# A change to a kernel

A Trainium2 kernel in Tile. Each change is traced through the code before it is run; then its result is given, and at the end why.

## The inputs

From the reference program:

~~~python
D_MODEL = 2048
BATCH = 1
SEQ = 512
DEPTH = 1
PLE_DIM = 256
SG_HEADS = 4
SG_HEAD_DIM = 128
SG_WIDTH = SG_HEADS * SG_HEAD_DIM
SG_CHUNK = 128
SC_GROUPS = 4
SC_GROUP_DIM = 128
SC_WIDTH = SC_GROUPS * SC_GROUP_DIM
SC_KERNEL = 3
GDN_HEADS = 8
GDN_HEAD_DIM = 128
GDN_WIDTH = GDN_HEADS * GDN_HEAD_DIM
GDN_CONV = 4
GDN_CHUNK = 64
MIX_WIDTH = SG_WIDTH + SC_WIDTH + GDN_WIDTH
D_FF = 4 * D_MODEL
EPS = 1e-6
IN_SIZES = (2 * SG_WIDTH, 3 * SC_WIDTH, 3 * GDN_WIDTH, GDN_WIDTH, GDN_HEADS, GDN_HEADS)
IN_COLS = int(sum(IN_SIZES))
IN_SPLITS = [int(s) for s in np.cumsum(IN_SIZES)[:-1]]
kernel_name = "hybrid_sgu_shortconv_gdn_block"
_first_inputs = setup_inputs
_narrow_inputs = setup_inputs
~~~

The reference program's inputs, by name, type and shape:

~~~text
x: float32 [1, 512, 2048]
p: float32 [1, 1, 512, 256]
norm_mix: float32 [1, 2048]
w_in: float32 [1, 2048, 6672]
sg_ln_g: float32 [1, 512]
sg_ln_b: float32 [1, 512]
sg_w: float32 [1, 4, 128, 128]
sg_b: float32 [1, 4, 128]
sc_conv: float32 [1, 3, 512]
gdn_conv: float32 [1, 4, 3072]
gdn_a_log: float32 [1, 8]
gdn_dt_bias: float32 [1, 8]
gdn_norm: float32 [1, 128]
out_norm_a: float32 [1, 512]
out_norm_b: float32 [1, 512]
w_o: float32 [1, 2048, 2048]
norm_ffn: float32 [1, 2048]
w_ff1: float32 [1, 2048, 8192]
w_ff2: float32 [1, 8192, 2048]
norm_ple: float32 [1, 2048]
w_ple_gate: float32 [1, 2048, 2048]
w_ple_proj: float32 [1, 256, 2048]
norm_final: float32 [2048]
~~~

## The kernel

This version passes the check below. Parts that the changes do not touch are left out, as marked.

~~~python
from contextlib import ExitStack
import numpy as np
import concourse.bass as bass
import concourse.tile as tile
from concourse import mybir
from concourse.masks import make_identity
from concourse._compat import with_exitstack
F32 = mybir.dt.float32
F32R = mybir.dt.float32r
BF16 = mybir.dt.bfloat16
U8 = mybir.dt.uint8
AF = mybir.ActivationFunctionType
ALU = mybir.AluOpType
AX = mybir.AxisListType
PSUM = bass.MemoryType.PSUM
P = 128
S = 512
NT = S // P
D = 2048
KD = D // P
DFF = 8192
H = 8
EPS = 1e-6
SG0, SC0, QKV0, Z0, AB0 = 0, 1024, 2560, 5632, 6656
NLEV = 7
WAIT = 16
# ... lines 27 to 35 stand in the diff
    j = np.arange(P)[None, :]
    low = np.zeros((P, P), np.float32)
    for l in range(NLEV):
        b = 1 << l
        low[((i // (2 * b)) == (j // (2 * b))) & ((i & b) != 0) & ((j & b) == 0)] = l + 1
    return low
@with_exitstack
def hybrid_block(ctx: ExitStack, tc: tile.TileContext, x, p, norm_mix, w_in, sg_ln_g, sg_ln_b, sg_w,
                 sg_b, sc_conv, gdn_conv, gdn_a_log, gdn_dt_bias, gdn_norm, out_norm_a, out_norm_b,
                 w_o, norm_ffn, w_ff1, w_ff2, norm_ple, w_ple_gate, w_ple_proj, norm_final,
                 lev_masks, out):
    nc = tc.nc
    x, p = x[0], p[0, 0]
    norm_mix, w_in, sg_ln_g, sg_ln_b, sg_w, sg_b = (a[0] for a in (norm_mix, w_in, sg_ln_g, sg_ln_b, sg_w, sg_b))
    sc_conv, gdn_conv = sc_conv[0], gdn_conv[0]
    w_o, w_ff1, w_ff2, w_ple_gate, w_ple_proj = (a[0] for a in (w_o, w_ff1, w_ff2, w_ple_gate, w_ple_proj))
    out = out[0]
    const = ctx.enter_context(tc.tile_pool(name="const", bufs=1))
# ... lines 54 to 60 stand in the diff
    sgctx = ExitStack()
    uvp = sgctx.enter_context(tc.tile_pool(name="uvp", bufs=1))
    uvg = uvp.tile([P, NT, 1024], F32, name="uvg")
    xctx = ExitStack()
    xp = xctx.enter_context(tc.tile_pool(name="xp", bufs=1))
    xt = [xp.tile([P, D], F32, name=f"x{tt}") for tt in range(NT)]
    gm = xp.tile([P, D], F32, name="gm")
    junk = xp.tile([P, D], BF16, name="junk")
    rh, rl = (r2.tile([P, KD, 256], F32R, name="r2") for _ in range(2))
    first = [(512, 240), (AB0, 16)]
    raw0 = uvg.rearrange("q a (b c) -> q (a b) c", c=256)
    nc.sync.dma_start(gm[:1], norm_mix.unsqueeze(0))
    for tt in range(NT):
        nc.sync.dma_start(xt[tt], x[tt * P:(tt + 1) * P])
        ks = slice(4 * tt, 4 * tt + 4)
        o = 0
        for c0, c in first:
            nc.sync.dma_start(raw0[:, ks, o:o + c],
                              w_in[4 * tt * P:(4 * tt + 4) * P, c0:c0 + c].rearrange("(a q) c -> q a c", q=P))
            o += c
    ident = const.tile([P, P], F32, name="ident")
    make_identity(nc, ident)
# ... lines 83 to 93 left out
    nc.scalar.activation(warm, eps, AF.Square)
# ... lines 95 to 104 left out
    for nm, src in (("gcw", gdn_conv.rearrange("j (g q) -> (j g) q", q=P)),
                    ("scw", sc_conv.rearrange("j (g q) -> (j g) q", q=P)),
                    ("ona", out_norm_a.rearrange("o (g q) -> (o g) q", q=P)),
                    ("onb", out_norm_b.rearrange("o (g q) -> (o g) q", q=P)),
                    ("gno", gdn_norm), ("sgb", sg_b)):
        n = src.shape[0]
        nc.scalar.dma_start(rows[r0:r0 + n], src)
        cols[nm] = (r0, n)
        r0 += n
    nrows = r0
    rows2 = gs.tile([2 * KD, P], F32, name="rows2")
    for i, src in enumerate((norm_ffn, norm_ple)):
        nc.scalar.dma_start(rows2[i * KD:(i + 1) * KD], src.rearrange("o (g q) -> (o g) q", q=P))
    alog = gs.tile([P, H], F32, name="alog")
    nc.scalar.dma_start(alog, gdn_a_log.broadcast_to([P, H]))
    dtb = gs.tile([P, H], F32, name="dtb")
    nc.scalar.dma_start(dtb, gdn_dt_bias.broadcast_to([P, H]))
    def rstd(dst, ssq, n, count):
        ms = small.tile([P, n], F32, name="rs_ms")
        nc.vector.tensor_scalar(ms, ssq, 1.0 / count, EPS, ALU.mult, ALU.add)
        nc.gpsimd.tensor_tensor(dst, ms, mhalf[:, :n], ALU.pow)
    def bc(ap, n):
# ... lines 127 to 152 stand in the diff
        o = 0
        for c0, c in segs:
            parts.append((lambda v, o=o, c=c: v[:, :, o:o + c],
                          wdram[k0 * P:(k0 + kc) * P, c0:c0 + c].rearrange("(a q) c -> q a c", q=P)))
            o += c
        return parts
    ahead = [0]
    bg = []
    def later(gen, wait=PUMP):
        bg.append([gen, wait])
    def step(entry):
        try:
            entry[1] = next(entry[0]) or PUMP
        except StopIteration:
            bg.remove(entry)
    def pump():
        for entry in list(bg):
            step(entry)
    def drain():
        while bg:
            pump()
    def tick():
        for entry in list(bg):
# ... lines 176 to 179 left out
        nc.tensor.matmul(ps, ah, bh, start=start, stop=False)
        nc.tensor.matmul(ps, ah, bl, start=False, stop=False)
        nc.tensor.matmul(ps, al, bh, start=False, stop=stop)
    def split(dh, dl, src, scale=None):
        if scale is None:
            nc.scalar.copy(dh, src)
            nc.vector.tensor_tensor(dl, src, dh.bitcast(F32), ALU.subtract)
        else:
            nc.scalar.activation(dh, src, AF.Copy, scale=scale)
            nc.vector.scalar_tensor_tensor(dl, src, scale, dh.bitcast(F32), ALU.mult, ALU.subtract)
    def transpose_split(pool, tag, src, th, tl, kt, tt):
        ps = pool.tile([P, 4, P], F32, name=tag)
        for q in range(4):
            nc.tensor.transpose(ps[:, q], src[:, q * P:(q + 1) * P], ident)
        split(th[:, kt:kt + 4, tt * P:(tt + 1) * P], tl[:, kt:kt + 4, tt * P:(tt + 1) * P], ps)
    pp = ctx
    pd = pp.enter_context(tc.tile_pool(name="pd", bufs=4, space=PSUM))
    pg = pp.enter_context(tc.tile_pool(name="pg", bufs=4, space=PSUM))
    XH = r1.tile([P, KD, S], F32R, name="XH")
    XL = r1.tile([P, KD, S], F32R, name="XL")
    def mix(k):
        return mixH[k // 8][:, k % 8], mixL[k // 8][:, k % 8]
    def token_major(wdram, segs, xh, xl, nk, psums, kc, order=None):
        n = sum(c for _, c in segs)
        order = order or range(0, nk, kc)
        for i, k0 in enumerate(order):
            wh, wl = wload((kc, n), seg_parts(wdram, segs, k0, kc))
            for a in range(kc):
                k = k0 + a
                for tt in range(NT):
                    ts = slice(tt * P, (tt + 1) * P)
                    mm3(psums[tt][:, :n], xh(k)[:, ts], xl(k)[:, ts], wh[:, a], wl[:, a],
                        i == 0 and a == 0, i == len(order) - 1 and a == kc - 1)
                    tick()
    def feature_major(src, nb, nk, kc, psums):
        for k0 in range(0, nk, kc):
            wh, wl = wload((kc, nb, P), src(k0, kc))
            for a in range(kc):
                k = k0 + a
                for b in range(nb):
                    ps = psums[b]
                    nc.tensor.matmul(ps, wh[:, a, b], XH[:, k], start=k == 0, stop=False)
                    nc.tensor.matmul(ps, wl[:, a, b], XH[:, k], start=False, stop=False)
                    nc.tensor.matmul(ps, wh[:, a, b], XL[:, k], start=False, stop=k == nk - 1)
                    tick()
    def col_blocks(w, cols):
        def src(k0, kc):
            return [(lambda v, b=b: v[:, :, b], w[k0 * P:(k0 + kc) * P, c:c + P].rearrange("(a q) c -> q a c", q=P))
                    for b, c in enumerate(cols)]
        return src
    ab = gs.tile([P, NT, 16], F32, name="ab")
    def gelu(tt, ps, segs):
        o = 0
        for c0, c in segs:
            nc.scalar.activation(uvg[:, tt, c0:c0 + c], ps[:, o:o + c], AF.Gelu_apprx_tanh)
            o += c
    for c in range(4):
        ps = pd.tile([P, 512], F32, name="d")
        nc.tensor.matmul(ps, ones[:1], gm[:1, c * 512:(c + 1) * 512], start=True, stop=True)
        nc.vector.tensor_copy(gm[:, c * 512:(c + 1) * 512], ps)
    for tt in range(NT):
        xv = xt[tt]
        ssq = small.tile([P, 1], F32, name="xssq")
        nc.scalar.activation(junk, xv, AF.Square, accum_out=ssq)
        rs = small.tile([P, 1], F32, name="xrs")
        rstd(rs, ssq, 1, D)
        for k in range(0, KD, 4):
            xs = xv[:, k * P:(k + 4) * P]
            nc.vector.scalar_tensor_tensor(xs, xs, rs, gm[:, k * P:(k + 4) * P], ALU.mult, ALU.mult)
        ks = slice(4 * tt, 4 * tt + 4)
        nc.scalar.copy(rh[:, ks], raw0[:, ks])
        nc.vector.tensor_tensor(rl[:, ks], raw0[:, ks], rh[:, ks].bitcast(F32), ALU.subtract)
        for k in range(0, KD, 4):
            transpose_split(pg, "g", xv[:, k * P:(k + 4) * P], XH, XL, k, tt)
    for tt in range(NT):
        ps = pd.tile([P, 512], F32, name="d")
        ts = slice(tt * P, (tt + 1) * P)
        for k in range(KD):
            mm3(ps[:, :256], XH[:, k, ts], XL[:, k, ts], rh[:, k], rl[:, k], k == 0, k == KD - 1)
# ... lines 259 to 261 left out
    ps = pg.tile([P, P], F32, name="g")
    nc.tensor.transpose(ps[:, :nrows], rows[:nrows], ident[:nrows, :nrows])
    ccol = gs.tile([P, P], F32, name="ccol")
    nc.vector.tensor_copy(ccol[:, :nrows], ps[:, :nrows])
    ps = pg.tile([P, P], F32, name="g")
    nc.tensor.transpose(ps[:, :2 * KD], rows2, ident[:2 * KD, :2 * KD])
    gcol = const.tile([P, 2 * KD], F32, name="gcol")
    nc.vector.tensor_copy(gcol, ps[:, :2 * KD])
    def cslice(nm):
        r0, n = cols[nm]
        return ccol[:, r0:r0 + n]
    ona, onb, gno, sgb = (cslice(nm) for nm in ("ona", "onb", "gno", "sgb"))
# ... lines 274 to 296 left out
    atd = [dram.tile([NT * (P + 1), P], F32, name=f"at{h}") for h in range(H)]
    td = [dram.tile([NT * (P + 1), P], F32, name=f"td{h}") for h in range(H)]
    nb = NT * P // BASE
    betad = dram.tile([S, H], F32, name="betad")
# ... lines 301 to 305 left out
    def prep():
        nc.vector.tensor_tensor(sp, av, mid(dtb, NT), ALU.add)
        nc.scalar.activation(t1, sp, AF.Abs)
        nc.scalar.activation(t1, t1, AF.Exp, scale=-1.0)
        nc.scalar.activation(t2, bv, AF.Exp, scale=-1.0)
        nc.scalar.activation(nea, alog, AF.Exp)
        nc.vector.tensor_scalar(t2, t2, 1.0, None, ALU.add)
# ... lines 313 to 315 left out
        nc.vector.tensor_scalar(t2, t1, 1.0, None, ALU.add)
        nc.scalar.activation(g, t2, AF.Ln)
        nc.vector.tensor_scalar(t2, t2, -1.0, None, ALU.add)
# ... lines 319 to 324 left out
        nc.vector.scalar_tensor_tensor(g, sp, 0.0, g, ALU.max, ALU.add)
        nc.vector.scalar_tensor_tensor(g, g, -1.0, mid(nea, NT), ALU.mult, ALU.mult)
        for _ in range(8):
            yield
        ps = pg.tile([P, 3, NT * H], F32, name="g")
# ... lines 330 to 335 left out
        nc.vector.tensor_tensor(gl, g, gh.bitcast(F32), ALU.subtract)
# ... lines 337 to 341 left out
        for h in range(H + 1):
            if h < H:
                gms[h] = [sg.tile([P, NT, P], F32R, name="gm" + nm, bufs=2) for nm in "hl"]
                for eng, t, v in zip((nc.gpsimd, nc.vector), gms[h], (gh, gl)):
                    eng.tensor_tensor(t, mid(triu, NT), bc(v[:, :, h].bitcast(F32), P), ALU.mult)
            if h:
                ps = pg.tile([P, NT, P], F32, name="g")
                for i, t in enumerate(gms[h - 1]):
# ... lines 350 to 354 left out
            yield
            if h % 2:
                yield
    sg = sgctx.enter_context(tc.tile_pool(name="sg", bufs=1))
    lng = sg.tile([P, 512], F32, name="lng")
    nc.scalar.dma_start(lng, sg_ln_g.unsqueeze(0).broadcast_to([P, 512]))
    lnb = sg.tile([P, 512], F32, name="lnb")
    nc.scalar.dma_start(lnb, sg_ln_b.unsqueeze(0).broadcast_to([P, 512]))
# ... lines 363 to 365 left out
    for h in range(4):
        nc.tensor.transpose(swps[:, h], sw[:, h], ident)
    swT = sg.tile([P, 4, P], F32, name="swT")
    nc.vector.tensor_tensor(swT, swps, mid(triu, 4), ALU.mult)
    mixH = [r2.tile([P, 8, S], F32R, name="r2")]
    mixL = [r2.tile([P, 8, S], F32R, name="r2")]
    vn = sg.tile([P, NT, 512], F32, name="vn")
    def ln():
        for tt in range(NT):
            v = uvg[:, tt, 512:].rearrange("q (h d) -> q h d", h=4)
            mu = sg.tile([P, 4], F32, name="mu", bufs=2)
            nc.vector.tensor_reduce(mu, v, AX.X, ALU.add)
            nc.vector.tensor_scalar(mu, mu, 1.0 / P, None, ALU.mult)
            vc = vn[:, tt].rearrange("q (h d) -> q h d", h=4)
            nc.vector.tensor_tensor(vc, v, bc(mu, P), ALU.subtract)
            sq = sg.tile([P, 4, P], F32, name="sgsq", bufs=2)
            nc.scalar.activation(sq, vc, AF.Square)
            var = sg.tile([P, 4], F32, name="var", bufs=2)
            nc.vector.tensor_reduce(var, sq, AX.X, ALU.add)
            rs = sg.tile([P, 4], F32, name="sgrs", bufs=2)
            rstd(rs, var, 4, P)
            nc.vector.tensor_tensor(vc, vc, bc(rs, P), ALU.mult)
            nc.vector.tensor_tensor(vn[:, tt], vn[:, tt], lng, ALU.mult)
            nc.vector.tensor_tensor(vn[:, tt], vn[:, tt], lnb, ALU.add)
            yield
            yield
            yield
# ... lines 393 to 399 stand in the diff
    drain()
# ... lines 401 to 407 stand in the diff
        yas = {}
        for i in range(4 + 3):
            if i < 4:
                hs = slice(i * P, (i + 1) * P)
                ps = pg.tile([P, NT, P], F32, name="g")
                nc.tensor.matmul(ps, swT[:, i], vn[:, :, hs], start=True, stop=True)
                ya = yas[i] = sg.tile([P, NT, P], F32, name="ya", bufs=4)
                nc.vector.scalar_tensor_tensor(ya, ps, sgb[:, i:i + 1], uvg[:, :, hs], ALU.add, ALU.mult)
                sq = sg.tile([P, 4, P], F32, name="sgsq", bufs=2)
                nc.scalar.activation(sq, ya, AF.Square)
                var = sg.tile([P, 4], F32, name="var", bufs=2)
                nc.vector.tensor_reduce(var, sq, AX.X, ALU.add)
                rs = sg.tile([P, 4], F32, name="sgrs", bufs=2)
                rstd(rs, var, 4, P)
                nc.vector.tensor_tensor(ya, ya, bc(rs, P), ALU.mult)
            if i >= 3:
                ps = pg.tile([P, NT, P], F32, name="g")
                for tt in range(NT):
                    nc.tensor.transpose(ps[:, tt], yas[i - 3][:, tt], ident)
                mh, ml = mix(i - 3)
                split(mh, ml, ps.rearrange("q a b -> q (a b)"), ona[:, i - 3:i - 2])
            yield
    mixd = [dram.tile([P, S], F32, name=f"mix{h}") for h in range(H)]
    gctx = ExitStack()
    if True:
        def conv(dst, src, taps, n, c):
            nc.scalar.activation(dst, src, AF.Copy, scale=taps[:, n - 1, c:c + 1])
            for j in range(1, n):
                nc.vector.scalar_tensor_tensor(dst[:, j:], src[:, :S - j], taps[:, n - 1 - j, c:c + 1], dst[:, j:],
                                               ALU.mult, ALU.add)
        def to_token(src):
            ps = pg.tile([P, NT, P], F32, name="g")
            for n in range(NT):
                nc.tensor.transpose(ps[:, n], src[:, n * P:(n + 1) * P], ident)
# ... lines 442 to 444 left out
        def ssq_of(src, nm, junk=None):
            r = gd.tile([P, NT], F32, name=nm, bufs=2)
            for n in range(NT):
                nc.scalar.activation(src[:, n] if junk is None else junk[:, n], src[:, n], AF.Square,
                                     accum_out=r[:, n:n + 1])
            return r
        def front(c, nm, ps):
            a = gd.tile([P, S], F32, name="f" + nm, bufs=1 if nm == "v" else 2)
            conv(a, ps, gcw, 4, c["h"] + {"q": 0, "k": 8, "v": 16}[nm])
            nc.scalar.activation(a, a, AF.Silu)
            c[nm] = a
        def gate_z(c, ps):
            c["z"] = gd.tile([P, S], F32, name="zs", bufs=2)
            nc.scalar.activation(c["z"], ps, AF.Silu)
        def gdn(c):
# ... lines 460 to 463 left out
            yield Y[0]
# ... lines 465 to 473 left out
            yield Y[1]
# ... lines 475 to 487 left out
            yield Y[2]
# ... lines 489 to 493 left out
            yield Y[3]
# ... lines 495 to 501 left out
            bd = blk[:]
            bd = bass.AP(tensor=bd.tensor, offset=bd.offset, ap=[list(bd.ap[0]), [BASE + 1, BASE]])
            nc.vector.tensor_scalar(rb, bd, EPS, None, ALU.add)
# ... lines 505 to 509 left out
            for j in range(BASE - 1):
                m = BASE - 1 - j
                pr = gd.tile([nb, BASE, BASE], F32, name="tbp", bufs=2)
                nc.gpsimd.tensor_tensor(pr[:, :m, :j + 1], blk[:, j, j + 1:].unsqueeze(2).broadcast_to([nb, m, j + 1]),
                                        tb[:, j, :j + 1].unsqueeze(1).broadcast_to([nb, m, j + 1]), ALU.mult)
                nc.gpsimd.tensor_tensor(tb[:, j + 1:, :j + 1], tb[:, j + 1:, :j + 1], pr[:, :m, :j + 1], ALU.add)
            nc.sync.dma_start(diag(td[h]), tb)
            while "v" not in f:
                yield 1
            yield Y[4]
# ... lines 520 to 522 left out
            yield WAIT
            while h and not done[h - 1]:
                yield 1
# ... lines 526 to 528 left out
            yield Y[5]
            nc.scalar.copy(U, back(T))
            for l in range(BASE.bit_length() - 1, NLEV):
                yield Y[6]
# ... lines 533 to 537 left out
                yield Y[7]
                ps = pg.tile([P, NT, P], F32, name="g")
                if l < NLEV - 1:
# ... lines 541 to 543 left out
                    yield Y[8]
                    nc.scalar.copy(U, back(T))
                else:
                    for n in range(NT):
                        nc.tensor.matmul(ps[:, n], pr[:, n], U[:, n], start=True, stop=True)
                    nc.scalar.copy(U[:P // 2, :, P // 2:], ps[:P // 2, :, P // 2:])
            o = gd.tile([P, NT, P], F32, name="o")
            st = None
            for n in range(NT):
                ks, qs = f["k"][:, n * P:(n + 1) * P], f["q"][:, n * P:(n + 1) * P]
                yield Y[9]
                if n:
                    ps = pg.tile([P, P], F32, name="g")
                    nc.tensor.matmul(ps, ks, st, start=True, stop=True)
                    w = gd.tile([P, P], F32, name="w")
                    nc.vector.scalar_tensor_tensor(w, ps, nber[:, n:n + 1], vb[:, n], ALU.mult, ALU.add)
                else:
                    w = vb[:, 0]
                if n:
                    yield Y[10]
# ... lines 564 to 566 left out
                nc.scalar.copy(vw, ps)
                if n < NT - 1:
                    vt = gd.tile([P, P], F32, name="vt")
                    nc.vector.tensor_scalar(vt, ps, etr[:, n:n + 1], None, ALU.mult)
                    yield Y[11]
# ... lines 572 to 574 left out
                    if n:
                        nc.vector.scalar_tensor_tensor(st2, st, el[:, n:n + 1], ps, ALU.mult, ALU.add)
                    else:
                        nc.vector.tensor_copy(st2, ps)
                if n:
                    ps = pg.tile([P, P], F32, name="g")
                    nc.tensor.matmul(ps, qs, st, start=True, stop=True)
                    nc.scalar.activation(o[:, n], ps, AF.Copy, scale=eg[:, n:n + 1])
                ps = pg.tile([P, P], F32, name="g")
                nc.tensor.matmul(ps, inT[:, n], vw, start=True, stop=True)
                if n:
                    nc.vector.tensor_tensor(o[:, n], o[:, n], ps, ALU.add)
# ... lines 587 to 590 left out
            oss = ssq_of(o, "oss", junk=gd.tile([P, NT, P], F32, name="pr"))
            cc = gd.tile([P, NT], F32, name="cc", bufs=2)
            nc.vector.tensor_tensor(cc, qrs, qrs, ALU.mult)
            nc.vector.tensor_tensor(cc, cc, oss, ALU.mult)
            ors = gd.tile([P, NT], F32, name="ors", bufs=2)
            rstd(ors, cc, NT, P)
            nc.vector.tensor_tensor(ors, ors, qrs, ALU.mult)
            nc.vector.tensor_tensor(o, o, bc(ors, P), ALU.mult)
            yield Y[12]
            ps = back(o)
            zs = f["z"]
            nc.vector.scalar_tensor_tensor(zs, ps.rearrange("q a b -> q (a b)"), gno, zs, ALU.mult, ALU.mult)
            nc.sync.dma_start(mixd[h], zs)
            done[h] = True
        done = [False] * H
        gd = None
        for h in range(H):
            c = {"h": h}
            ps = [pd.tile([P, S], F32, name="d") for _ in range(2)]
# ... lines 610 to 616 stand in the diff
                sct = tc.tile_pool(name="sct", bufs=1, side="right")
                sc = sct.__enter__()
                gd = gctx.enter_context(tc.tile_pool(name="gd", bufs=1))
            while h > 1 and not done[h - 2]:
                pump()
            front(c, "k", ps[0])
# ... lines 623 to 629 stand in the diff
            t = sc.tile([P, S], F32, name="st", bufs=2)
            nc.scalar.copy(t, ps[1])
            nc.vector.tensor_tensor(t, t, ps[2], ALU.mult)
            y = sc.tile([P, S], F32, name="sy")
            conv(y, t, scw, 3, gi)
            nc.vector.tensor_tensor(y, y, ps[0], ALU.mult)
            sq = sc.tile([P, S], F32, name="st", bufs=2)
            nc.scalar.activation(sq, y, AF.Square)
            for _ in range(4):
                yield
            sps = pg.tile([P, S], F32, name="g")
            nc.tensor.matmul(sps, ones, sq, start=True, stop=True)
            rs = sc.tile([P, S], F32, name="st", bufs=2)
            nc.scalar.activation(rs, sps, AF.Sqrt, bias=eps, scale=1.0 / P)
            nc.vector.reciprocal(rs, rs)
            nc.vector.tensor_tensor(y, y, rs, ALU.mult)
            mh, ml = mix(4 + gi)
            split(mh, ml, y, onb[:, gi:gi + 1])
        for gi in range(4):
            ps = [pd.tile([P, S], F32, name="d") for _ in range(3)]
            feature_major(col_blocks(w_in, [SC0 + 512 * i + gi * P for i in range(3)]), 3, KD, 2, ps)
            if gi == 1:
                drain()
                gctx.close()
                r2b = ctx.enter_context(tc.tile_pool(name="r2b", bufs=2))
                res = ctx.enter_context(tc.tile_pool(name="res", bufs=1))
# ... lines 656 to 662 stand in the diff
            next(gen)
            later(gen)
    hs = []
    def load_residual():
        yield from ()
        sct.__exit__(None, None, None)
        gsp.__exit__(None, None, None)
        hp = ctx.enter_context(tc.tile_pool(name="hp", bufs=1))
        for tt in range(NT):
            t = hp.tile([P, D], F32, name=f"h{tt}")
            nc.scalar.dma_start(t, x[tt * P:(tt + 1) * P])
            hs.append(t)
    def chain(*gens):
        for gen in gens:
            yield from gen
    last = bg.pop()
    later(chain(last[0], load_residual()), last[1])
    XH = r1.tile([P, KD, S], F32R, name="XH")
    XL = r1.tile([P, KD, S], F32R, name="XL")
    sets = [0]
    def banks(n=NT):
        pool, nm = ((pd, "d"), (pg, "g"))[sets[0] % 2]
        sets[0] += 1
        return [pool.tile([P, 512], F32, name=nm) for _ in range(n)], pool, nm
    def accumulate(tt, c, ps, scale=None):
        hc = hs[tt][:, c * 512:(c + 1) * 512]
        if scale is None:
            nc.vector.tensor_tensor(hc, hc, ps, ALU.add)
        else:
# ... lines 692 to 698 stand in the diff
        ps = pool.tile([P, S], F32, name=nm)
        for tt in range(NT):
# ... lines 701 to 721 stand in the diff
            nc.scalar.activation(ps[tt], hc, AF.Square, accum_out=ss[:, tt, c:c + 1])
        def rest():
            for j in (2 * c, 2 * c + 1):
                if g0 == 0 and j in FAST:
                    fast_tiles(j, pool, nm)
                    yield
                    yield
                else:
                    for k in (2 * j, 2 * j + 1):
                        plain_tile(k, pool, nm, g0)
                        yield
        later(rest())
    def rcols(ss, nm):
        s1 = res.tile([P, NT], F32, name=nm + "s")
        nc.vector.tensor_reduce(s1, ss, AX.X, ALU.add)
        r = res.tile([P, NT], F32, name=nm)
        rstd(r, s1, NT, D)
        return r
    ss = res.tile([P, NT, 4], F32, name="ss1")
    extra = {}
    for part in (1, 0):
# ... lines 743 to 749 stand in the diff
                for tt in range(NT):
# ... lines 751 to 770 stand in the diff
            for tt in range(NT):
                nc.tensor.transpose(ps[:, tt], ptok[:, tt], ident)
            split(pH[:, k], pL[:, k], ps.rearrange("q a b -> q (a b)"))
            yield
    ss2 = res.tile([P, NT, 4], F32, name="ss2")
    def pair_combos(v):
        b = v.rearrange("q (a b) -> q a b", b=P)
# ... lines 778 to 813 stand in the diff
                k = 2 * j + a
                for b, dst in ((0, ba), (1, bd)):
                    for h0, h1 in ((0, HS), (HS, S)) if i == 0 and a == 0 and b else ((0, S),):
                        nc.tensor.matmul(dst.rearrange("q a b -> q (a b)")[:, h0:h1], wh[:, a, b], XH[:, k, h0:h1],
                                         start=False, stop=False)
                    nc.tensor.matmul(dst, wl[:, a, b], XH[:, k], start=False, stop=False)
# ... lines 820 to 834 stand in the diff
              for t, o in ((hb[0], 0), (hb[0], 8), (hb[1], 0))]
    def up():
        for g in range(2 * NCH):
            yield from up_group(g, *((pg, "g") if g == 1 else (pd, "d")))
    def down(ch, c):
        ps, pool, nm = banks() if ch == NCH - 1 else ([pg.tile([P, 512], F32, name="g") for _ in range(NT)], pg, "g")
        for half in range(2):
            hh, hl = hidden[(2 * ch + half) % 3]
            k0 = 4 * ch + 2 * half
            wh, wl = wload((2, 512), seg_parts(w_ff2, [(c * 512, 512)], k0, 2))
            for a in range(2):
                for tt in range(NT):
                    ts = slice(tt * P, (tt + 1) * P)
                    mm3(ps[tt], hh[:, a, ts], hl[:, a, ts], wh[:, a], wl[:, a], not half and a == 0, half == 1 and a == 1)
                    tick()
            if half and ch < NCH - 1:
                for tt in range(NT):
                    accumulate(tt, c, ps[tt], rf)
# ... lines 853 to 869 stand in the diff
        for _ in down(NCH - 1, c):
            pass
        if c == 1:
            pk = r2b.tile([P, 8, S], F32R, name="r2")
            pH, pL = pk[:, 0:2], pk[:, 2:4]
            entry = bg.pop()
            later(chain(entry[0], load_p(pd, "d")), entry[1])
    rp = res.tile([P, NT], F32, name="rp")
    def scale_cols():
        s1 = res.tile([P, NT], F32, name="rps")
        nc.vector.tensor_reduce(s1, ss2, AX.X, ALU.add)
        rstd(rp, s1, NT, D)
        yield
    later(scale_cols())
    ss = res.tile([P, NT, 5], F32, name="ss3")
# ... lines 885 to 891 stand in the diff
        pj = pjs[:, (c0 // 512) % 2, tt, c0 % 512:c0 % 512 + n]
        hc = hs[tt][:, c0:c0 + n]
        nc.scalar.activation(ps[:, :n], ps[:, :n], AF.Sigmoid, scale=rp[:, tt:tt + 1])
        nc.vector.tensor_tensor(pj, pj, ps[:, :n], ALU.mult)
        nc.vector.tensor_tensor(hc, hc, pj, ALU.add)
        nc.scalar.activation(ps[:, :n], hc, AF.Square, accum_out=ss[:, tt, i:i + 1])
        nc.vector.tensor_tensor(hc, hc, gr[:, c0 % 512:c0 % 512 + n], ALU.mult)
    xh, xl = lambda k: XH[:, k], lambda k: XL[:, k]
    ple(0)
    ple(1)
    for c0, n, i in ((0, 512, 0), (512, 512, 1), (1024, 512, 2), (1536, 256, 3)):
        if i in (1, 2):
# ... lines 904 to 917 stand in the diff
        for k in range(KD):
            mm3(ps[tt][:, :256], xh(k)[:, ts], xl(k)[:, ts], rh[:, k], rl[:, k], k == 0, k == KD - 1)
        finish(tt, 1792, 256, 4, ps[tt], gr)
        s1 = small.tile([P, 1], F32, name="fs")
        nc.vector.tensor_reduce(s1, ss[:, tt], AX.X, ALU.add)
        rr = small.tile([P, 1], F32, name="fr")
        rstd(rr, s1, 1, D)
        ht = hs[tt]
        nc.scalar.activation(ht[:, :768], ht[:, :768], AF.Copy, scale=rr)
        nc.sync.dma_start(out[tt * P:(tt + 1) * P, :768], ht[:, :768])
        nc.vector.tensor_scalar(ht[:, 768:], ht[:, 768:], rr, None, ALU.mult)
        nc.scalar.dma_start(out[tt * P:(tt + 1) * P, 768:], ht[:, 768:])
_INS = ['x', 'p', 'norm_mix', 'w_in', 'sg_ln_g', 'sg_ln_b', 'sg_w', 'sg_b', 'sc_conv', 'gdn_conv',
        'gdn_a_log', 'gdn_dt_bias', 'gdn_norm', 'out_norm_a', 'out_norm_b', 'w_o', 'norm_ffn', 'w_ff1',
        'w_ff2', 'norm_ple', 'w_ple_gate', 'w_ple_proj', 'norm_final']
_OUTS = [((1, 512, 2048), 'float32')]
def kernel(**inputs):
    import concourse.bacc as bacc
    from concourse.bass_utils import run_bass_kernel_spmd
# ... lines 937 to 939 left out
    for name, a in named:
        arrays[f"in_{name}_dram"] = a
        args.append(nc.dram_tensor(f"in_{name}_dram", a.shape, mybir.dt.from_np(a.dtype), kind="ExternalInput").ap())
    for i, (shape, dtype) in enumerate(_OUTS):
        args.append(nc.dram_tensor(f"out_{i}_dram", shape, mybir.dt.from_np(np.dtype(dtype)), kind="ExternalOutput").ap())
# ... lines 945 to 948 left out
~~~

## The check

Each version is built for the chip and then run in the instruction-level simulator with its race detector on. The run must end, and the outputs must be finite and agree with the reference within bounds. A version can fail by a data race, a semaphore race, a deadlock, NaN or inf, wrong values, a read of memory that it has not written, or a refusal by the build. The simulator fills memory that was never written with NaN and refuses most reads of bytes that still belong to an earlier tile. Tile gives a tile its slot at its first write; tiles of one tag take their slots in the order in which the code first writes them, while other ready work may be reordered; a deadlock over slots is found when the kernel is built.

## Change 1, to the kernel above

~~~diff
--- before.py
+++ after.py
@@ -27,9 +27,16 @@
 Y = (13, 1, 3, 3, 9, 6, 4, 3, 3, 1, 3, 4, 12)
 BASE = 16
 PUMP = 3
+GLOW = ()
+ILOW = (1, 3, 5, 7)
+RING = 2816
+KC1 = 1
+KC2 = 2
+KC3 = 1
 HS = S // 2
-FAST = (0, 1, 2, 3, 4, 6)
-PLAIN = (5, 7)
+FAST = (0, 1, 2, 3, 4, 5, 6, 7)
+PLAIN = ()
+NXR = 8
 AHEAD1 = 200
 def block_levels():
     i = np.arange(P)[:, None]
@@ -54,7 +61,9 @@
     dram = ctx.enter_context(tc.tile_pool(name="dram", bufs=1, space=bass.MemoryType.DRAM))
     r1 = ctx.enter_context(tc.tile_pool(name="r1", bufs=1))
     r2 = ctx.enter_context(tc.tile_pool(name="r2", bufs=2))
-    wst = ctx.enter_context(tc.tile_pool(name="wst", bufs=3))
+    wst = ctx.enter_context(tc.tile_pool(name="wst", bufs=1))
+    ring = [wst.tile([P, RING], dt, name=nm) for nm, dt in (("wraw", F32), ("wh", F32R), ("wl", F32R))]
+    spot = [0]
     small = ctx.enter_context(tc.tile_pool(name="small", bufs=2))
     gsp = tc.tile_pool(name="gs", bufs=1, side="right")
     gs = gsp.__enter__()
@@ -127,26 +136,30 @@
         return ap.unsqueeze(2).broadcast_to([ap.shape[0], ap.shape[1], n])
     def mid(ap, n):
         return ap.unsqueeze(1).broadcast_to([ap.shape[0], n, ap.shape[1]])
-    def wload(shape, parts, dst=None, combine=None):
+    def place(n):
+        at = spot[0] if spot[0] + n <= RING else 0
+        spot[0] = at + n
+        return at
+    def wload(shape, parts, dst=None, combine=None, low=nc.vector):
         n = int(np.prod(shape))
+        at = place(n)
         def view(t):
-            t = t[:, :n]
+            t = t[:, at:at + n]
             if len(shape) == 1:
                 return t
             if len(shape) == 2:
                 return t.rearrange("q (a b) -> q a b", a=shape[0])
             return t.rearrange("q (a b c) -> q a b c", a=shape[0], b=shape[1])
-        raw = wst.tile([P, 1024], F32, name="wraw")
+        rv = view(ring[0])
         if dst is None:
-            dst = view(wst.tile([P, 1024], F32R, name="wh")), view(wst.tile([P, 1024], F32R, name="wl"))
-        rv = view(raw)
+            dst = view(ring[1]), view(ring[2])
         with tc.high_priority(offset=ahead[0]):
             for sel, src in parts:
                 nc.sync.dma_start(sel(rv), src)
             if combine:
                 combine(rv)
             nc.scalar.copy(dst[0], rv)
-            nc.vector.tensor_tensor(dst[1], rv, dst[0].bitcast(F32), ALU.subtract)
+            low.tensor_tensor(dst[1], rv, dst[0].bitcast(F32), ALU.subtract)
         return dst
     def seg_parts(wdram, segs, k0, kc):
         parts = []
@@ -393,7 +406,7 @@
     later(prep())
     ps = [pd.tile([P, 512], F32, name="d") for _ in range(NT)]
     segs = [(752, 272), (0, 120)]
-    token_major(w_in, segs, lambda k: XH[:, k], lambda k: XL[:, k], KD, ps, 2)
+    token_major(w_in, segs, lambda k: XH[:, k], lambda k: XL[:, k], KD, ps, KC1)
     for tt in range(NT):
         gelu(tt, ps[tt], segs)
     ahead[0] = 2000
@@ -401,7 +414,7 @@
     later(ln())
     ps = [pg.tile([P, 512], F32, name="g") for _ in range(NT)]
     segs = [(120, 392)]
-    token_major(w_in, segs, lambda k: XH[:, k], lambda k: XL[:, k], KD, ps, 2)
+    token_major(w_in, segs, lambda k: XH[:, k], lambda k: XL[:, k], KD, ps, KC1)
     for tt in range(NT):
         gelu(tt, ps[tt], segs)
     def sgu():
@@ -610,7 +623,7 @@
             if h == 0:
                 drain()
                 later(sgu())
-            feature_major(col_blocks(w_in, [QKV0 + 1024 + h * P, QKV0 + h * P]), 2, KD, 4, ps)
+            feature_major(col_blocks(w_in, [QKV0 + 1024 + h * P, QKV0 + h * P]), 2, KD, KC2, ps)
             if h == 0:
                 drain()
                 sgctx.close()
@@ -623,7 +636,7 @@
             front(c, "q", ps[1])
             later(gdn(c))
             ps = [pd.tile([P, S], F32, name="d") for _ in range(2)]
-            feature_major(col_blocks(w_in, [QKV0 + 2048 + h * P, Z0 + h * P]), 2, KD, 4, ps)
+            feature_major(col_blocks(w_in, [QKV0 + 2048 + h * P, Z0 + h * P]), 2, KD, KC2, ps)
             front(c, "v", ps[0])
             gate_z(c, ps[1])
         def short_conv(gi, ps):
@@ -656,7 +669,9 @@
                 mixH.append(r2b.tile([P, 8, S], F32R, name="r2"))
                 mixL.append(r2b.tile([P, 8, S], F32R, name="r2"))
                 for h in range(H):
-                    mt = res.tile([P, S], F32, name="xa" if h % 2 else "xs")
+                    if h % 2 == 0:
+                        mt2 = res.tile([P, 4, HS], F32, name="xs").rearrange("q (t a) b -> q t (a b)", t=2)
+                    mt = mt2[:, h % 2]
                     nc.sync.dma_start(mt, mixd[h])
                     split(*mix(8 + h), mt)
             gen = short_conv(gi, ps)
@@ -692,7 +707,7 @@
             nc.vector.scalar_tensor_tensor(hc, ps, scale[:, tt:tt + 1], hc, ALU.mult, ALU.add)
         return hc
     def grow(src, c):
-        t = res.tile([P, 512], F32, name="xs")
+        t = res.tile([P, 4, HS], F32, name="xs")[:, :2].rearrange("q a b -> q (a b)")
         nc.scalar.dma_start(t, src[:, c * 512:(c + 1) * 512].broadcast_to([P, 512]))
         return t
     def plain_tile(k, pool, nm, g0):
@@ -701,21 +716,37 @@
             nc.tensor.transpose(ps[:, tt * P:(tt + 1) * P], hs[tt][:, k * P:(k + 1) * P], ident)
         split(XH[:, k], XL[:, k], ps, gcol[:, g0 + k:g0 + k + 1])
     def fast_tiles(j, pool, nm):
-        xa = res.tile([P, 2, 2, HS], F32, name="xa")
-        for i in range(2):
-            k = 2 * j + i
-            ps = pool.tile([P, S], F32, name=nm)
+        ps = []
+        for k in (2 * j, 2 * j + 1):
+            t = pool.tile([P, S], F32, name=nm)
             for tt in range(NT):
-                nc.tensor.transpose(ps[:, tt * P:(tt + 1) * P], hs[tt][:, k * P:(k + 1) * P], ident)
-            nc.scalar.activation(xa[:, i], ps.rearrange("q (a b) -> q a b", a=2), AF.Copy, scale=gcol[:, k:k + 1])
-        xs = res.tile([P, 3, HS], F32, name="xs")
-        nc.vector.tensor_tensor(xs[:, 0], xa[:, 0, 1], xa[:, 1, 1], ALU.add)
-        nc.vector.tensor_tensor(xs[:, 1], xs[:, 0], xa[:, 0, 0], ALU.subtract)
-        nc.vector.tensor_tensor(xs[:, 2], xa[:, 1, 0], xs[:, 1], ALU.subtract)
-        nc.vector.tensor_tensor(xa[:, 0, 1], xa[:, 0, 0], xa[:, 0, 1], ALU.subtract)
-        ks = slice(2 * j, 2 * j + 2)
-        split(XH[:, ks], XL[:, ks], xa.rearrange("q a b c -> q a (b c)"))
-        split(*extra[j], xs)
+                nc.tensor.transpose(t[:, tt * P:(tt + 1) * P], hs[tt][:, k * P:(k + 1) * P], ident)
+            ps.append(t)
+        g = [gcol[:, k:k + 1] for k in (2 * j, 2 * j + 1)]
+        xs = res.tile([P, 4, HS], F32, name="xs")
+        lo, hi = slice(0, HS), slice(HS, S)
+        def fma(dst, i, half, other, op):
+            nc.vector.scalar_tensor_tensor(dst, ps[i][:, half], g[i], other, ALU.mult, op)
+        nc.scalar.activation(xs[:, 3], ps[0][:, hi], AF.Copy, scale=g[0])
+        fma(xs[:, 0], 1, hi, xs[:, 3], ALU.add)
+        fma(xs[:, 1], 0, lo, xs[:, 0], ALU.subtract)
+        fma(xs[:, 2], 1, lo, xs[:, 1], ALU.add)
+        fma(xs[:, 3], 0, lo, xs[:, 3], ALU.subtract)
+        k = 2 * j
+        split(XH[:, k, lo], XL[:, k, lo], ps[0][:, lo], g[0])
+        split(XH[:, k + 1], XL[:, k + 1], ps[1], g[1])
+        split(XH[:, k, hi], XL[:, k, hi], xs[:, 3])
+        for parts, low in zip(extra[j], (False, True)):
+            o = 0
+            for i, t in enumerate(parts):
+                n = t.shape[1]
+                if low:
+                    hi_ = high[i] if len(high) == len(parts) else high[0][:, o:o + n]
+                    nc.vector.tensor_tensor(t, xs[:, o:o + n], hi_.bitcast(F32), ALU.subtract)
+                else:
+                    nc.scalar.copy(t, xs[:, o:o + n])
+                o += n
+            high = parts
     def residual(c, ps, pool, nm, ss, g0, scale=None):
         for tt in range(NT):
             hc = accumulate(tt, c, ps[tt], scale)
@@ -743,7 +774,7 @@
         for c in range(4):
             ps, pool, nm = banks()
             token_major(w_o[part * 1024:(part + 1) * 1024], [(c * 512, 512)], lambda k: mix(8 * part + k)[0],
-                        lambda k: mix(8 * part + k)[1], 8, ps, 2)
+                        lambda k: mix(8 * part + k)[1], 8, ps, KC3)
             if part and c == 0:
                 drain()
             if part:
@@ -751,20 +782,28 @@
                     accumulate(tt, c, ps[tt])
                 if c == 3:
                     xb = [r2b.tile([P, 16, HS], F32R, name="r2") for _ in range(2)]
-                    for i in range(4):
-                        o = 6 * (i % 2)
-                        extra[FAST[i]] = xb[i // 2][:, o:o + 3], xb[i // 2][:, o + 3:o + 6]
-                    extra[FAST[4]] = xb[0][:, 12:15], xb[1][:, 12:15]
+                    xr = res.tile([P, NXR, HS], F32R, name="xr")
+                    three = [t[:, i:i + 3] for t in xb for i in range(0, 15, 3)] + [xr[:, i:i + 3] for i in range(0, NXR - 2, 3)]
+                    one = [xb[0][:, 15:], xb[1][:, 15:]] + [xr[:, i:i + 1] for i in range(NXR // 3 * 3, NXR)]
+                    for j in FAST[:5]:
+                        extra[j] = [three.pop(0)], [three.pop(0)]
+                    if len(three) > 1:
+                        extra[FAST[5]] = [three.pop(0)], [three.pop(0)]
+                    else:
+                        extra[FAST[5]] = [three.pop(0)], [one.pop(0) for _ in range(3)]
             else:
                 if c == 3:
                     hb = [r2.tile([P, 16, HS], F32R, name="r2") for _ in range(2)]
-                    extra[FAST[5]] = hb[1][:, 8:11], hb[1][:, 11:14]
+                    extra[FAST[6]] = [hb[1][:, 8:11]], [hb[1][:, 11:14]]
+                    one += [hb[1][:, 14:15], hb[1][:, 15:]]
+                    for j in FAST[7:]:
+                        extra[j] = [one.pop(0) for _ in range(3)], [one.pop(0) for _ in range(3)]
                 residual(c, ps, pool, nm, ss, 0)
     rf = rcols(ss, "rf")
     nc.vector.tensor_tensor(rf, rf, rf, ALU.mult)
     def load_p(pool, nm):
         for k in range(2):
-            ptok = res.tile([P, NT, P], F32, name="xa")
+            ptok = res.tile([P, 4, HS], F32, name="xs")[:, :2].rearrange("q a (b c) -> q (a b) c", b=2)
             nc.scalar.dma_start(ptok, p.rearrange("(a q) c -> q a c", q=P)[:, :, k * P:(k + 1) * P])
             yield 5
             ps = pool.tile([P, NT, P], F32, name=nm)
@@ -778,36 +817,51 @@
         nc.vector.tensor_tensor(b[:, 4:6], b[:, 0:4:3], b[:, 1:2].broadcast_to([P, 2, P]), ALU.subtract)
         nc.vector.tensor_tensor(b[:, 1], b[:, 3], b[:, 4], ALU.add)
         nc.vector.tensor_tensor(b[:, 6], b[:, 2], b[:, 1], ALU.subtract)
+    def pairs(e):
+        return tuple(z[:, 0] for z in e)
     def up_group(g, pool, nm):
         ba, bb, bc_, bd = (pool.tile([P, 2, HS], F32, name=nm) for _ in range(4))
         def src(j):
             return w_ff1[2 * j * P:(2 * j + 2) * P, g * 256:(g + 1) * 256].rearrange("(a q) c -> q a c", q=P)
         for i, j in enumerate(FAST):
             wh, wl = wload((7 * P,), [(lambda v: v[:, :4 * P].rearrange("q (a c) -> q a c", a=2), src(j))],
-                           combine=pair_combos)
+                           combine=pair_combos, low=nc.gpsimd if g in GLOW and i in ILOW else nc.vector)
             k = 2 * j
-            eh, el_ = extra[j]
-            xs = [(XH[:, k, :HS], XL[:, k, :HS]), (XH[:, k + 1, :HS], XL[:, k + 1, :HS]), (eh[:, 2], el_[:, 2]),
-                  (XH[:, k + 1, HS:], XL[:, k + 1, HS:]), (eh[:, 0], el_[:, 0]), (eh[:, 1], el_[:, 1]),
-                  (XH[:, k, HS:], XL[:, k, HS:])]
+            e = list(zip(*(z if len(z) > 1 else [z[0][:, q:q + 1] for q in range(3)] for z in extra[j])))
+            xs = [(XH[:, k, :HS], XL[:, k, :HS]), (XH[:, k + 1, :HS], XL[:, k + 1, :HS]), pairs(e[2]),
+                  (XH[:, k + 1, HS:], XL[:, k + 1, HS:]), pairs(e[0]), pairs(e[1]), (XH[:, k, HS:], XL[:, k, HS:])]
             for m, (slot, dst, half) in enumerate(((0, bc_, 0), (2, ba, 0), (3, bd, 0), (6, ba, 1), (4, bc_, 1),
                                                    (1, bb, 0), (5, bb, 1))):
                 ws = slice(slot * P, (slot + 1) * P)
                 xh, xl = xs[m]
-                stop = i == len(FAST) - 1 and m in (4, 6)
+                stop = i == len(FAST) - 1 and m in ((4, 6) if PLAIN else (2, 3, 4, 6))
                 ps = dst[:, half]
                 nc.tensor.matmul(ps, wh[:, ws], xh, start=i == 0 and m in (0, 1, 2, 5), stop=False)
                 nc.tensor.matmul(ps, wl[:, ws], xh, start=False, stop=False)
                 nc.tensor.matmul(ps, wh[:, ws], xl, start=False, stop=stop)
                 if m % 2:
                     tick()
+            if PLAIN or i < len(FAST) - 1:
+                yield
+        s = res.tile([P, 4, HS], F32, name="xs")
+        nc.scalar.copy(s[:, 0], bc_[:, 0])
+        nc.vector.tensor_tensor(s[:, 1], s[:, 0], bb[:, 0], ALU.subtract)
+        nc.vector.tensor_tensor(s[:, 2], s[:, 1], bb[:, 1], ALU.add)
+        sa, v = s[:, 0:4:2], s[:, 1:4:2]
+        nc.vector.tensor_tensor(v, s[:, 1:3], bc_[:, 1:2].broadcast_to([P, 2, HS]), ALU.subtract)
+        def finish():
+            nc.vector.tensor_tensor(sa, sa, ba, ALU.add)
+            n = 2 if PLAIN else 1
+            nc.vector.tensor_tensor(v[:, :n], v[:, :n], bd[:, :n], ALU.add)
+            hh, hl = hidden[g % 3]
+            for o, t in ((0, sa), (1, v)):
+                nc.scalar.activation(t, t, AF.Relu)
+                nc.scalar.activation(t, t, AF.Square)
+                dh, dl = (z[:, o].rearrange("q (a b) -> q a b", a=2) for z in (hh, hl))
+                split(dh, dl, t)
+        if not PLAIN:
+            finish()
             yield
-        s = res.tile([P, 3, HS], F32, name="xs")
-        v = res.tile([P, 2, HS], F32, name="xa")
-        nc.scalar.copy(s[:, 0], bc_[:, 0])
-        nc.vector.tensor_tensor(s[:, 1], s[:, 0], bb[:, 0], ALU.add)
-        nc.vector.tensor_tensor(s[:, 2], s[:, 1], bb[:, 1], ALU.add)
-        nc.vector.tensor_tensor(v, s[:, 1:], bc_[:, 1:2].broadcast_to([P, 2, HS]), ALU.subtract)
         for i, j in enumerate(PLAIN):
             wh, wl = wload((2, 2, P), [(lambda v: v.rearrange("q a b c -> q a (b c)"), src(j))])
             for a in range(2):
@@ -820,15 +874,7 @@
                     nc.tensor.matmul(dst, wh[:, a, b], XL[:, k], start=False, stop=i == len(PLAIN) - 1 and a == 1)
                     tick()
             if i == len(PLAIN) - 1:
-                sa = s[:, 0:3:2]
-                nc.vector.tensor_tensor(sa, sa, ba, ALU.add)
-                nc.vector.tensor_tensor(v, v, bd, ALU.add)
-                hh, hl = hidden[g % 3]
-                for o, t in ((0, sa), (1, v)):
-                    nc.scalar.activation(t, t, AF.Relu)
-                    nc.scalar.activation(t, t, AF.Square)
-                    dh, dl = (z[:, o].rearrange("q (a b) -> q a b", a=2) for z in (hh, hl))
-                    split(dh, dl, t)
+                finish()
             yield
     NCH = DFF // 512
     hidden = [(t[:, o:o + 4].rearrange("q (a b) c -> q a (b c)", a=2), t[:, o + 4:o + 8].rearrange("q (a b) c -> q a (b c)", a=2))
@@ -853,17 +899,22 @@
             yield
         if ch == NCH - 1:
             residual(c, ps, pool, nm, ss2, KD, rf)
+    spot[0] = 0
     u = up()
     for _ in range(16):
         next(u)
     drain()
     for ch in range(NCH - 1):
         for c in range(4):
-            for _ in down(ch, c):
+            if ch == 0 and c == 0:
                 next(u)
+            for i, _ in enumerate(down(ch, c)):
                 next(u)
+                if ch or c < 3 or i == 0:
+                    next(u)
     for _ in u:
         pass
+    sets[0] += 1
     XH = r1.tile([P, KD, S], F32R, name="XH")
     XL = r1.tile([P, KD, S], F32R, name="XL")
     for c in range(4):
@@ -885,7 +936,7 @@
     pjs = r2b.tile([P, 2, NT, 512], F32, name="r2")
     def ple(c):
         ps, pool, nm = banks()
-        token_major(w_ple_proj, [(c * 512, 512)], lambda k: pH[:, k], lambda k: pL[:, k], 2, ps, 2)
+        token_major(w_ple_proj, [(c * 512, 512)], lambda k: pH[:, k], lambda k: pL[:, k], 2, ps, KC3)
         for tt in range(NT):
             nc.scalar.copy(pjs[:, c % 2, tt], ps[tt])
     def finish(tt, c0, n, i, ps, gr):
@@ -904,14 +955,15 @@
             ple(i + 1)
         gr = grow(norm_final.unsqueeze(0), c0 // 512)
         ps, pool, nm = banks()
-        token_major(w_ple_gate, [(c0, n)], xh, xl, KD, ps, 2 if n == 512 else 4)
+        token_major(w_ple_gate, [(c0, n)], xh, xl, KD, ps, KC3 if n == 512 else 2 * KC3)
         for tt in range(NT):
             finish(tt, c0, n, i, ps[tt], gr)
     drain()
     rh = r2.tile([P, KD, 256], F32R, name="r2")
     rl = r2b.tile([P, KD, 256], F32R, name="r2")
-    for k0 in range(0, KD, 4):
-        wload((4, 256), seg_parts(w_ple_gate, [(1792, 256)], k0, 4), dst=(rh[:, k0:k0 + 4], rl[:, k0:k0 + 4]))
+    for k0 in range(0, KD, 2 * KC3):
+        ks = slice(k0, k0 + 2 * KC3)
+        wload((2 * KC3, 256), seg_parts(w_ple_gate, [(1792, 256)], k0, 2 * KC3), dst=(rh[:, ks], rl[:, ks]))
     ps, pool, nm = banks()
     for tt in range(NT):
         ts = slice(tt * P, (tt + 1) * P)
~~~

### Trace

1. Hunks in order.
- Constants: `FAST` holds all eight pairs, `PLAIN = ()`, `GLOW = ()`, `RING = 2816`, `KC1..3`, `NXR = 8`.
- `wst`: three rotating tags of [P,1024] × 3 become three single tiles of [P,2816]; `place` picks the offset; `low` picks the engine.
- `token_major`/`feature_major` calls: smaller `kc`.
- `mt`, `grow`, `ptok`: tag "xa" is dropped; all use "xs" at [P,4,HS].
- `fast_tiles`: rewritten with `fma` reading two PSUM tiles; `extra[j]` becomes lists of parts.
- `extra`: slots in `xb`, new tile `xr`, `hb[1]`.
- `up_group`: new `stop` set, `s` of 4 rows, sign change on `bb[:, 0]`, `finish()`.
- Driver loop: new `next(u)` counts, `spot[0] = 0`, `sets[0] += 1`.
- Final `wload`s: 2 k-tiles each.

2. Ring. Sizes n are 392, 512, 768, 896, all under 2816, and `place` wraps to 0 when `spot[0] + n > RING`. Can a load overwrite weights before their matmuls are traced? `token_major`, `feature_major` and `down` issue every matmul on `wh`, `wl` before their next `wload` or `yield`. In `up_group` the `yield` follows the seven products. The background generators printed call no `wload`. Tile orders a later write of a ring range behind the earlier reads. Space: 3 × 11264 B against 9 × 4096 B, a drop of 3072 B. `low` is always `nc.vector`, since `GLOW` is empty.

3. Pool `res`. Its `bufs=1`. "xs" grows from 3072 to 4096 B, "xa" (4096 B) goes, `xr` adds 8 × 256 × 4 = 8192 B: net +5120 B, or +2048 B with the ring. The total cannot be formed from the printed lines. `mt2` is allocated for even h; both halves are loaded and split before the next `mt2` is written, so one slot suffices.

4. Slots of `extra`. `three` = 5 + 5 + `range(0, 6, 3)` = 12 entries. `one` = two from `xb` plus `xr[:, 6]`, `xr[:, 7]` = 4. `FAST[:5]` pops 10, leaving 2, so `len(three) > 1` gives pair 5 `xr[:, 0:3]` and `xr[:, 3:6]`. Pair 6 takes `hb[1][:, 8:14]`. `one` grows to 6 and pair 7 pops all six. `hidden` uses `hb[0]` 0:16 and `hb[1]` 0:8, disjoint from rows 8:16. Every row has one owner.

5. Copy loop in `fast_tiles`. For one part of width 3: the high pass copies `xs[:, 0:3]`, then `high = parts`; the low pass uses `high[0]`. For pair 7: three parts of width 1, `o` = 0, 1, 2, `high[i]` matches. `xs` rows 0 to 3 are all written before any read. Each `fma` has one PSUM tensor input, `other` in SBUF; `split` with a scale reads PSUM plus an SBUF `dh`. Both `ps` tiles are live together in a pool of 4, after the `Square` into `ps[tt]` has been traced, so slots free up.

6. Algebra. Let A0, A1 be the lo and hi token halves of k-tile 2j times g0, and B0, B1 those of 2j+1 times g1.
- Old: xs0 = A1+B1, xs1 = A1+B1−A0, xs2 = B0−xs1, XH[k,hi] = A0−A1.
- `scalar_tensor_tensor` computes (ps·g) op other, as `split` shows. New: xs3 = A1; xs0 = B1+A1; xs1 = A0−xs0 = −old; xs2 = B0+xs1 = old; xs3 = A0−A1 = old.
- xs1 is `e[1]`, used at m = 5 into `bb[:, 0]`, which is now negated. `s[:, 1] = s[:, 0] − bb[:, 0]` restores the old value. The sign is consistent.

7. Evacuation. `sa = s[:, 0:4:2]` is rows 0, 2, as before. `v = s[:, 1:4:2]` is rows 1, 3, written from `s[:, 1:3]`: row 1 in place, row 3 from row 2. Row 2 is only read and row 3 only written, so element order cannot matter; with a PSUM second input no two-port mode applies. Is `n = 1` enough for `bd`? `bd[:, 1]` was written only by the `PLAIN` matmuls; the fast products write (3, bd, 0) alone. Adding `bd[:, :1]` avoids the unwritten half, and row 3 needs nothing more.

8. PSUM flags. Each [P,2,256] fp32 tile is one 2 KiB bank. `start` at i = 0 for m = 0, 1, 2, 5 hits the first write of `bc_`, `ba`, `bd`, `bb`; the second halves find cleared bits and overwrite, the idiom in the Trainium skill, "PSUM — Partial Sum Buffer". The last writers are m = 3 (`ba`), 2 (`bd`), 4 (`bc_`), 6 (`bb`), matching `(2, 3, 4, 6)`.

9. Yields. Each group yields 7 + 1 = 8 times as before; the 8th follows `finish()`. Total 32 × 8 = 256. Driver: 16 first. `down` yields twice per call, judging by 16 + 15 × 16 = 256 in the old code. New ch = 0: 1 extra; c = 0..2 give 12; c = 3 gives 2 + 1 = 3; sum 16. Total stays 256, so no `StopIteration`.

10. `hidden[g % 3]` timing. `down(ch)` reads groups 2ch (half 0) and 2ch+1 (half 1). In ch = 0, next 17 comes first; c = 0: 18,19 | 20,21; c = 1: half 0, then 22,23; half 1, then 24,25. Next 24 finishes group 2 into `hidden[2]`, which ch = 0 does not read. c = 3: half 0 reads `hidden[0]`, then 30,31; half 1, then 32 finishes group 3 into `hidden[0]`, after its last read. For ch = 1 (start 32): c = 1 ends at 40, finishing group 4 into `hidden[1]`; ch = 1 reads `hidden[2]`, `hidden[0]`. c = 3 ends at 48, group 5 into `hidden[2]` after both halves. ch = 14 ends at 256 with group 31; ch = 15 reads groups 30, 31, both done.

11. Is `extra[6]`, `extra[7]` written before use? They come from `rest()` of c = 3, queued by `later`. `up_group(0)` starts without a `drain()` and relies on `tick()`, three per i. Old: j = 6 was needed at i = 5 and plain 7 at the end. New: j = 6 at i = 6 after 18 ticks, j = 7 at i = 7 after 21. With a wait of `PUMP = 3` per step, j = 6 runs about tick 3 and j = 7 after two yields, about tick 9. The body of `tick` is left out; by these counts the margin is wide. `e = list(...)` and `xs = [...]` only build views.

12. Slot cycles. During group 0 `rest()` takes PSUM from its `pool` while `up_group` holds four "d" tiles. Eight `banks()` calls from `sets = [0]` leave the c = 3 call on `pg`, which is free until group 1. "xs" in `finish` is written and released inside one step, now with no `PLAIN` matmuls between, and `fast_tiles` completes its use of "xs" without a yield. `sets[0] += 1` makes the final `down` start on `pg`; `load_p(pd, "d")` is chained after c = 1's `rest` on `pd`. `ptok` holds "xs" over `yield 5`; in that phase g0 = KD, so only `plain_tile` runs and no other "xs" user intervenes; `grow` follows later in the order of writes.

13. Weighing. The algebra, flags, yield counts and slot ownership hold. The riskiest new access is the write into `hidden[0]` by group 3, closed by `if ch or c < 3 or i == 0`, which holds next 32 until after `down(0, 3)`. Open risks are SBUF space (+2048 B net, total unknown) and the unseen `tick`. A pass is expected.

Verdict before the run: it passes the check (chance of passing: 73 in 100).

### Result

The version passed the check.

## Why change 1 passed

A near version read memory that it had not written, or went out of bounds:

~~~text
RuntimeError: Attempt to read data for psum tensor d_7850 (id: 404) accessed memory that's potentially conflicting with
  - d_7726 (line 721, id: 400)
~~~

From that version to this one:

~~~diff
--- before.py
+++ after.py
@@ -852,5 +852,6 @@
         def finish():
             nc.vector.tensor_tensor(sa, sa, ba, ALU.add)
-            nc.vector.tensor_tensor(v, v, bd, ALU.add)
+            n = 2 if PLAIN else 1
+            nc.vector.tensor_tensor(v[:, :n], v[:, :n], bd[:, :n], ALU.add)
             hh, hl = hidden[g % 3]
             for o, t in ((0, sa), (1, v)):
~~~

With `PLAIN = ()` the loop whose matmuls wrote the whole of `bd` never runs. The only product left for `bd` is `(3, bd, 0)`, which writes `bd[:, 0]`, so `bd[:, 1]` has no writer. `n = 2 if PLAIN else 1` limits the add to `v[:, :1]` and `bd[:, :1]`. Row 3 of `s` is complete from `s[:, 2]` minus `bc_[:, 1:2]`.

The near version kept `tensor_tensor(v, v, bd, ALU.add)`, which reads both halves, and stopped on a read of `d_7850` conflicting with `d_7726`. The message does not name `bd`, but the two versions differ in that add alone and `v` lies in SBUF, so `d_7850` is `bd`. Line 721, given for `d_7726`, is by the hunk header `t = pool.tile([P, S], F32, name=nm)` in `fast_tiles`, so `d_7726` is an earlier tile of tag "d". The same full add stands in the earlier passing kernel, where the matmuls for `PLAIN = (5, 7)` wrote both halves first.

The deciding rule comes from the check and the message: most reads of bytes that still belong to an earlier tile are refused, as this one was. The Trainium skill, "PSUM — Partial Sum Buffer", agrees: the first matmul of a group clears the written-bits of the bank, not its data, so unwritten bytes keep old values. On a chip the near version would likely add stale data into the hidden activations (not run). The simulator pass settles nothing about the chip.

The trace in hindsight. The forecast was right. Step 7 decided it, by asking who writes `bd[:, 1]`.

Step 2: "Sizes n are 392, 512, 768, 896" omits 1024, from `wload((2, 512), ...)` in `down`; it also fits 2816.

Step 13: the condition "holds next 32 until after `down(0, 3)`" is false. Next 32 follows the second yield of that call with or without it; the condition drops a 33rd call in ch = 0 and keeps the total at 256, not 257. The riskiest access was the `bd` read.

Step 11 rested on the left-out body of `tick`, step 3 on a space total that could not be formed. The result settles both for this build and run.

To carry over. When a constant change empties a loop of matmuls, list again the writers of each part of every PSUM tile that the loop wrote, and check each evacuating read against the parts that still have one.
